# A change to a kernel

A Trainium2 kernel in raw Bass. Each change is traced through the code before it is run; then its result is given, and at the end why.

## The inputs

From the reference program:

~~~python
D_MODEL = 1024
BATCH = 1
SEQ = 512
DEPTH = 1
MIX_WIDTH = D_MODEL
ATTN_WIDTH = MIX_WIDTH // 2
POOL_WIDTH = MIX_WIDTH - ATTN_WIDTH
N_DIFF_HEADS = 4
DIFF_HEAD_DIM = ATTN_WIDTH // (2 * N_DIFF_HEADS)
DIFF_VALUE_DIM = 2 * DIFF_HEAD_DIM
ROT_DIM = DIFF_HEAD_DIM // 4
ROPE_THETA = 500000.0
Q_BLOCK = 128
POOL_WINDOWS = (2, 4, 8, 16)
N_POOL_GROUPS = len(POOL_WINDOWS)
POOL_GROUP_DIM = POOL_WIDTH // N_POOL_GROUPS
IN_COLS = 3 * ATTN_WIDTH + POOL_WIDTH
N_EXPERT_GROUPS = 4
EXPERTS_PER_GROUP = 8
N_EXPERTS = N_EXPERT_GROUPS * EXPERTS_PER_GROUP
TOP_K_IN_GROUP = 2
D_EXPERT = D_MODEL // 2
MOE_BLOCK = 128
RMS_EPS = 1e-6
N_MOD = 6
DEPTH_2 = 2
F32 = jnp.float32
GDN_HEADS = 6
GDN_DK = 64
GDN_DV = 64
GDN_CONV = 5
GDN_CHUNK = 64
GDN_QK_W = GDN_HEADS * GDN_DK
GDN_W = GDN_HEADS * GDN_DV
GDN_QKV_W = 2 * GDN_QK_W + GDN_W
MLA_HEADS = 6
MLA_NOPE = 64
MLA_ROPE = 32
MLA_V = 64
MLA_Q_RANK = 192
MLA_KV_RANK = 128
MLA_QBLOCK = 128
ROPE_THETA_2 = 10000.0
RWKV_HEADS = 4
def setup_inputs(seed=0):
    out = dict(first_inputs(seed))
    for name, value in second_inputs(seed + 1).items():
        if name != "x":
            out[name + "_2"] = value
    return out
def setup_inputs(seed=0):
    import zlib
    import numpy as np
    out = dict(_drawn_inputs(seed))
    spreads = {}
    factors = {'norm1_g': 8.0,
     'lambda_q1': 64.0,
     'lambda_k1': 7.563,
     'lambda_q2': 5.569,
     'lambda_k2': 8.0,
     'subln_g': 8.0,
     'pool_scale': 3.464,
     'norm2_g': 7.787,
     'b_router_group': 8.0,
     'b_router_expert': 8.0,
     'gdn_norm_g_2': 6.115,
     'mla_q_norm_g_2': 8.0,
     'mla_kv_norm_g_2': 8.0,
     'rwkv_w2_2': 3.186,
     'rwkv_a0_2': 3.741,
     'rwkv_k_k_2': 6.19,
     'rwkv_k_a_2': 5.74,
     'rwkv_ln_g_2': 6.559,
     'rwkv_ln_b_2': 7.101,
     'final_norm_g_2': 8.146}
    for name, (base, spread) in spreads.items():
        noise = np.random.default_rng([zlib.crc32(name.encode()), seed]).standard_normal(out[name].shape)
        drawn = base * np.exp(spread * noise) if base else spread * noise
        out[name] = jnp.asarray(drawn.astype(out[name].dtype))
    for name, factor in factors.items():
        out[name] = (out[name] * factor).astype(out[name].dtype)
    return out
~~~

## The kernel

This version passes the check below. Parts that the changes do not touch are left out, as marked.

~~~python
from contextlib import ExitStack
import numpy as np
import concourse.bass as bass
from concourse import mybir
F32 = mybir.dt.float32
I32 = mybir.dt.int32
U32 = mybir.dt.uint32
ALU = mybir.AluOpType
ACT = mybir.ActivationFunctionType
AX = mybir.AxisListType
P = 128
T = 512
D = 1024
KD = D // P
TT = T // P
UNIT = 4096
SLOTS = 6
EPS = 1e-6
HEADS, HD = 4, 64
N_EXP, FE = 32, 512
# ... lines 21 to 24 left out
N_BLK = N_EXP + N_MORE
# ... lines 26 to 40 left out
N_CN = _cols(CN, [("ident", 128), ("ones", 128), ("blk", 128), ("rotA", 128), ("cosA", 512), ("sinA", 512),
# ... lines 42 to 60 left out
def take(eng, sem, value=1):
    eng.wait_ge(sem, value)
    eng.sem_clear(sem)
class Count:
    def __init__(self, eng, sem):
        self.eng, self.sem, self.n = eng, sem, 0
# ... lines 67 to 74 left out
        self.eng, self.sem, self.n = eng, sem, 0
# ... lines 76 to 89 left out
def build(nc, xT_d, par1, row1, cn, invcnt, w_ada, w_in, w_pool, w_out, w_rg, w_re, w_gate, w_up, w_down,
          w2, out):
    ctx = ExitStack()
    with ctx:
# ... lines 94 to 96 left out
        def sem(name):
            if name not in sems:
                sems[name] = ctx.enter_context(nc.semaphore(name))
            return sems[name]
# ... lines 101 to 110 left out
        first_only = ("silu_c", "raw_ready", "v_ready", "u_ready", "qk_ready", "mix_ready", "x_mixed", "router_loaded",
                      "pool_w_loaded", "scores_done", "pooled", "params_loaded", "choices_full", "h_stored", "h_ready",
                      "x_loaded", "y_stored", "routed", "y_summed")
# ... lines 114 to 121 left out
        xT = sb("xT", [P, KD, T])
        hT = sb("hT", [P, KD, T])
        ARENA = 39300
        arena = sb("arena", [P, ARENA])
        ring = arena[:, 0:SLOTS * UNIT].rearrange("p (s n) -> p s n", s=SLOTS)
# ... lines 127 to 131 left out
        work = arena[:, SLOTS * UNIT:SLOTS * UNIT + 13000]
        banks = ctx.enter_context(nc.psum_tensor("bank", [P, 8, 512], F32))
        bank = [banks[:, i, :] for i in range(8)]
        for_act = [sem(f"for_act{i}") for i in range(8)]
        for_dve = [sem(f"for_dve{i}") for i in range(8)]
        bank_free = [sem(f"bank_free{i}") for i in range(8)]
        slot_full = [sem(f"slot_full{i}") for i in range(SLOTS)]
        slot_free = [sem(f"slot_free{i}") for i in range(SLOTS)]
# ... lines 140 to 145 left out
        ident, ones, blk = const("ident"), const("ones"), const("blk")
# ... lines 147 to 163 left out
        ar = Area()
        qkT = ar(8, T)
        v_tok = ar(TT, 512)
        u_pad = ar(4, T + 2 * POOL_PAD)
        att0 = ar.at
        raw = ar(2, T)
        rtmp = ar(2, T)
        ar.at = att0
# ... lines 172 to 177 stand in the diff
        sq = sb("sq", [P, 2, T])
        rs = sb("rs", [P, T])
        gs = sb("gs", [P, 2, 8])
        mixT = hT
        lgT = sq[0:36, 0, :]
        pool_w = sb("pool_w", [P, 4, P])
        w_router = sb("w_router", [P, KD, 36])
        stat = small[:, 32:48].rearrange("p (a b) -> p a b", a=2)
# ... lines 186 to 210 left out
        M12, Ms = am(2, TT, N_EXP), am(TT, N_EXP)
        M1, M2 = M12[:, 0], M12[:, 1]
        posn, prod, prod12 = am(TT, N_EXP), am(TT, N_EXP), am(2, TT, N_EXP)
        nblk, ends, base = am(N_EXP), am(N_EXP), am(N_EXP)
        before = am(TT, N_EXP)
        dst_f, more_f = am(2, TT), am(MORE)
        more_t = am(N_MORE, N_EXP)
# ... lines 218 to 231 left out
        out_at = len(units) - 2
        N1 = len(units)
        assert N1 % SLOTS == 0
        def slot(n, k=8):
            return ring[:, n % SLOTS, :].rearrange("p (k n) -> p k n", k=k)
# ... lines 237 to 282 left out
        R_k = [sq[:, d, :].rearrange("p (s t n) -> p s t n", s=2, t=TT) for d in range(2)]
# ... lines 284 to 318 left out
            return r_wa[:, 0, :] if i == 6 else (r_r, r_k, r_v)[i // 2][:, i % 2, :]
        rx = Area(0, arena, 2 * UNIT)
        r_bt, r_kmt = rx(2, 2, T), rx(2, 2, T)
        r_ktok = [rx(TT, P) for _ in range(2)]
        r_BT, r_Bn = [rx(T) for _ in range(2)], [rx(T) for _ in range(2)]
        r_X = [mix[:, 3 + d, :] for d in range(2)]
        la = Area(W0, arena, ARENA)
        m_cq, m_ckv, m_kr, m_tmp = la(2, T), la(1, T), la(1, T), la(2, T)
# ... lines 327 to 332 stand in the diff
        m_gate = la(8, T)
        GATED = (0, 1, 2, 6, 7, 3, 4, 5)
        def sp_second(sp):
            take(sp, sem("go_sp"))
            with sp.Fori(0, LAYERS) as l:
                def unit(n):
                    take(sp, slot_free[n % 2])
# ... lines 340 to 352 stand in the diff
                unit(6)
                take(sp, sem("go_sp"))
                uq = w2["mla_w_uq"][bass.ds(l, 1)]
                sp.dma_start(m_wuq[:, 0, :], uq[:, 0:P, :].rearrange("a k n -> k (a n)")).then_inc(sem("small_w_full"), 16)
                sp.dma_start(m_wuq[0:64, 1, :], uq[:, P:192, :].rearrange("a k n -> k (a n)")).then_inc(sem("small_w_full"), 16)
# ... lines 358 to 371 stand in the diff
                    if tiles:
                        pe.wait_ge(sem("tiles_full"), k + 1)
                    m = pe.matmul(bank[b][lo:lo + w, :], slot2(n)[:, k, c:c + w], hT[:, k, :], start=(k == 0), stop=(k == KD - 1))
                if tiles:
                    pe.sem_clear(sem("tiles_full"))
                return m
            def ts(t):
# ... lines 379 to 384 left out
            def norm_over_heads(i=0):
                j = i % 2
                take(pe, bank_free[6 + j])
                take(pe, sem(f"sq_full{j}"))
                pe.matmul(bank[6 + j][:, :], blk, sq[:, j, :], start=True, stop=True).then_inc(for_act[6 + j], 1)
# ... lines 390 to 690 left out
            def sumsq_tile(i):
                if i == 0:
                    take(pe, bank_free[1])
                take(pe, sem(f"sq_full{i % 2}"))
                last = i == KD - 1
                pe.matmul(bank[1][:, :], ones, sq[:, i % 2, :], start=(i == 0), stop=last)\
                  .then_inc(for_act[1] if last else sem(f"sq_free{i % 2}"), 1)
            with pe.Fori(0, LAYERS) as l:
                for i in range(9):
# ... lines 700 to 711 left out
                    if 1 <= i < 7:
                        j = i - 1
                        take(pe, bank_free[RS_BANK[j]])
                        take(pe, sem(f"sq_full{j % 2}"))
                        pe.matmul(bank[RS_BANK[j]][:, :], blk, sq[:, j % 2, :], start=True, stop=True).then_inc(sem(f"sq_free{j % 2}"), 1)
                    if i == 6:
# ... lines 718 to 723 left out
                        for f in range(2):
                            m = pe.matmul(bank[2 + 3 * f][:, 64:112], ones[half(f), :], g_g[half(f)].rearrange("p t c -> p (t c)"),
# ... lines 726 to 772 left out
                sumsq(4, 2, 0, rows=[P, 64])
                sumsq(6, 1, 0)
# ... lines 775 to 800 left out
                raw_full.clear()
                for t in range(TT):
                    take(pe, bank_free[6 + t % 2])
                    pe.matmul(bank[6 + t % 2][:, 0:384], m_ckv[:, 0, ts(t)],
                              m_wukv.rearrange("p (h x) -> p h x", h=MH)[:, :, 64:128], start=True, stop=True)\
                      .then_inc(for_act[6 + t % 2], 1)
                gate(6, 6)
                gate(7, 7)
# ... lines 809 to 826 stand in the diff
                            take(pe, bank_free[6 + hp % 2])
                        for kt in range(TT):
                            for e in range(2):
                                m = pe.matmul(bank[6 + hp % 2][64 * e:64 * e + 64, ts(q)],
                                              m_vtok[:, kt, (2 * hp + e) * 64:(2 * hp + e + 1) * 64], m_wT[:, p % 2, e, ts(kt)],
                                              start=(kt == 0), stop=(kt == TT - 1))
                        m.then_inc(for_dve[6 + hp % 2] if q == TT - 1 else sem("turned_used"), 1)
                pe.sem_clear(sem("probs_ready"))
                pe.sem_clear(sem("turned_ready"))
                for m_ in range(8):
                    n, b = 8 + m_ // 4, 4 + m_ % 4
                    if m_ % 4 == 0:
                        take(pe, slot_full[n % 2], 16)
                    take(pe, bank_free[b])
                    for i, k in enumerate(GATED):
                        if m_ == 0:
                            pe.wait_ge(sem("tiles_full"), i + 1)
                        m = pe.matmul(bank[b][:, :], slot2(n)[:, k, (m_ % 4) * P:(m_ % 4 + 1) * P], mix[:, k, :],
                                      start=(i == 0), stop=(i == KD - 1))
# ... lines 846 to 854 stand in the diff
                chain(act.activation(dst, src, func, **kw))
                act.sem_inc(bank_free[b], 1)
            def meet():
                act.sem_inc(sem("act_here"), 1)
                take(act, sem("go_act"))
            def square(src, j, rows=P):
                take(act, sem(f"sq_free{j}"))
                act.activation(sq[0:rows, j, :], src, ACT.Square).then_inc(sem(f"sq_full{j}"), 1)
            def root(b, scale, last=0, eps=eps_col, bias=None):
# ... lines 864 to 867 left out
                act.sem_inc(sem(f"sq_free{last}"), 1)
                kw = {} if bias is None else {"bias": bias}
                act.activation(rs[:], rs[:], ACT.Exp, scale=-0.5, **kw).then_inc(sem("rs_full"), 1)
            def roots(n, src, buf, scale, bias=lambda i: None):
                def logarithm(i):
                    move(6 + i % 2, buf(i), bank[6 + i % 2][:, :], ACT.Ln, bias=eps_col, scale=scale)
                    act.sem_inc(sem(f"sq_free{i % 2}"), 1)
# ... lines 875 to 886 left out
            def squares():
                for i in range(KD):
                    act.wait_ge(sem("x_tiles"), i + 1)
                    square(xT[:, i, :], i % 2)
# ... lines 891 to 908 left out
            with act.Fori(0, LAYERS) as l:
                for i in range(9):
# ... lines 911 to 915 left out
                    if i % 3 == 2:
                        act.sem_inc(slot_free[(i // 3) % 2], 1)
# ... lines 918 to 921 left out
                    if i == 5:
# ... lines 923 to 925 left out
                        act.activation(g_ln, g_ln, ACT.Ln, bias=ones[:, 0:1]).then_inc(sem("func_full"), 1)
                        for j in range(4):
                            length(j)
                    if i == 6:
                        for j in range(4, 6):
                            act.wait_ge(sem(f"sq_free{j % 2}"), 1)
# ... lines 932 to 984 left out
                act.sem_inc(slot_free[0], 1)
                norm_in.wait()
                for i in range(2):
                    take(act, sem(f"sq_free{i}"))
                    act.activation(sq[:, i, :], r_k[:, i, :], ACT.Square, scale=par2("k_k", i)).then_inc(sem(f"sq_full{i}"), 1)
# ... lines 990 to 994 left out
                for i in range(2):
                    move(6 + i, r_X[i], bank[6 + i][:, :], ACT.Ln, bias=eps_col, scale=1.0)
                    act.sem_inc(sem(f"sq_free{i}"), 1)
# ... lines 998 to 1031 left out
                act.sem_inc(slot_free[1], 1)
# ... lines 1033 to 1066 left out
                def length_out(i):
                    move(6 + i % 2, g_rs_out[:, i, :], bank[6 + i % 2][:, :], ACT.Ln, bias=eps_col, scale=1.0 / 64)
                    act.sem_inc(sem(f"sq_free{i % 2}"), 1)
# ... lines 1070 to 1083 left out
                for i in range(2):
                    move(6 + i, r_kr[:, 0, i, 0], bank[6 + i][:, :], ACT.Ln, bias=const2("eps_ln"), scale=1.0 / 64)
                    act.sem_inc(sem(f"sq_free{i}"), 1)
# ... lines 1087 to 1097 left out
                act.sem_inc(slot_free[1], 1)
# ... lines 1099 to 1101 left out
                move(4, m_tmp[:, 0, :], bank[4][:, :], ACT.Ln, bias=eps_col, scale=1.0 / 192)
                act.sem_inc(sem("sq_free1"), 1)
                square(m_ckv[:, 0, :], 0)
                move(6, m_tmp[:, 1, :], bank[6][:, :], ACT.Ln, bias=eps_col, scale=1.0 / 128)
                act.sem_inc(sem("sq_free0"), 1)
                exponentials(2, lambda i: m_tmp[:, i, :])
                def gate(i, b):
                    move(b, m_gate[:, i, :], bank[b][:, :], ACT.Silu)
                    act.sem_inc(sem("gate_full"), 1)
                    if i % 4 == 3:
                        act.sem_inc(slot_free[(6 + i // 4) % 2], 1)
# ... lines 1113 to 1124 left out
                    move(6 + t % 2, m_vtok[:, t, :], bank[6 + t % 2][:, 0:384])
                gate(6, 6)
                gate(7, 7)
                n = MH * TT
                for i in range(n + 4):
                    if i < n:
                        act.wait_ge(sem("maxima_ready"), i + 1)
                        chain(act.activation(m_pr[:, i % 4, :], bank[i % 4][:, :], ACT.Exp, bias=m_st[:, i % 4, 0:1],
# ... lines 1133 to 1140 stand in the diff
                        act.sem_inc(sem("turned_ready"), 1)
                act.sem_clear(sem("maxima_ready"))
                take(act, sem("turned_used"), n // 2)
# ... lines 1144 to 1149 stand in the diff
            def meet():
                pool.sem_inc(sem("pool_here"), 1)
                take(pool, sem("go_pool"))
            meet()
            with pool.Fori(0, LAYERS) as l:
                take(pool, sem("tok_full"), 2)
                for ht in range(3):
                    for d in range(2):
# ... lines 1158 to 1177 left out
                        chain(pool.tensor_tensor(KM, KM, r_k[:, ct, :], ALU.mult))
                    chain(pool.tensor_tensor(r_bon[ct], r_kmt[:, ct, 0], r_kmt[:, ct, 1], ALU.add))
                    for e in range(2):
                        chain(pool.tensor_tensor(r_bt[:, ct, e], r_bt[:, ct, e], r_kk[:, ct, :], ALU.mult))
                        pool.sem_inc(sem("r_km_full"), 1)
                sa_full.clear()
                meet()
                take(pool, sem("kr_full"))
# ... lines 1186 to 1191 stand in the diff
                chain.wait()
                take(dve, sem("act_here"))
                take(dve, sem("pool_here"))
                for name in ("go_act", "go_pool") + (("go_sp",) if sp else ()):
                    dve.sem_inc(sem(name), 1)
            def times_rs(dst, src, col=None):
                take(dve, sem("rs_full"))
                if col is None:
# ... lines 1200 to 1212 left out
            with dve.Fori(0, LAYERS) as l:
# ... lines 1214 to 1496 left out
                chain(dve.scalar_tensor_tensor(m_cq[:, 0, :], m_cq[:, 0, :], par2("qn_g"), m_tmp[:, 0, :], ALU.mult, ALU.mult))
                chain(dve.scalar_tensor_tensor(m_cq[0:64, 1, :], m_cq[0:64, 1, :], par2("qn_g", 1)[0:64], m_tmp[0:64, 0, :], ALU.mult, ALU.mult))
                dve.sem_inc(sem("latent_in_full"), 1)
                take(dve, sem("rs_full"), 2)
                chain(dve.scalar_tensor_tensor(m_ckv[:, 0, :], m_ckv[:, 0, :], par2("kvn_g"), m_tmp[:, 1, :], ALU.mult, ALU.mult))
                dve.sem_inc(sem("latent_in_full"), 1)
                rot = slice(64, 96)
                def rotate(x, b, j):
                    take(dve, for_dve[b])
                    chain(dve.tensor_tensor(m_tmp[rot, j, :], bank[b][rot, :], sinM[rot, :], ALU.mult))
                    dve.sem_inc(bank_free[b], 1)
                    chain(dve.tensor_tensor(x, x, cosM[rot, :], ALU.mult))
                    chain(dve.tensor_tensor(x, x, m_tmp[rot, j, :], ALU.add))
# ... lines 1510 to 1548 left out
                        dve.sem_inc(sem("probs_ready"), 1)
                dve.sem_clear(sem("exps_ready"))
                gated(5, 6)
                for m_ in range(8):
                    b = 4 + m_ % 4
                    take(dve, for_dve[b])
                    chain(dve.tensor_tensor(xT[:, m_, :], xT[:, m_, :], bank[b][:, :], ALU.add))
                    dve.sem_inc(sem("x_tiles"), 1)
# ... lines 1557 to 1563 stand in the diff
                                             ALU.mult).then_inc(sem("tiles_full"), 1)
                chain(dve.memset(small[:, 100:101], 0.0))
                dve.sem_inc(sem("rs_free"), 1)
                dve.sem_inc(sem("par_free"), 1)
                chain.reset()
# ... lines 1569 to 1579 stand in the diff
                    src = w[0].rearrange("(i j) d n -> i j d n", j=1 if e_j is None else 2)
                    src = src[bass.ds(e, 1), 0 if e_j is None else e_j]
                    c = 1 if i < 2 else 2
                    src = src.rearrange("a (c p k) n -> p (a c) (k n)", c=c, p=P)
                    sp.dma_start(slot(ring_at + i, c), src).then_inc(slot_full[ring_at + i], 16)
            with sp.Fori(0, N_EXP // 2) as pair:
                for j in range(2):
                    expert_weights(j, pair, 3 * j)
            sp.wait_ge(sem("routed"), 2)
            n_more = sp.value_load(meta[0:1, N_MORE:MORE], min_val=0, max_val=N_MORE)
            with sp.Fori(0, N_MORE) as m:
                with sp.If(m < n_more):
                    expert = sp.value_load(meta[0:1, bass.ds(m, 1)], min_val=0, max_val=N_EXP - 1)
                    expert_weights(None, expert, 0)
            sp.wait_ge(sem("y_stored"), 1)
            for t in range(TT):
                sp.dma_start(y_tok[:, t], y_d[2 * t * P:2 * (t + 1) * P, :].rearrange("(p k) d -> p k d", k=2))\
                  .then_inc(slot_full[2 + t], 16)
            sp.dma_start(c2, w2["cn"]).then_inc(sem("const2_full"), 16)
            sp_second(sp)
        @block.gpsimd
        def _(pool):
            for b in range(8):
                pool.sem_inc(bank_free[b], 1)
            for s in range(SLOTS):
                pool.sem_inc(slot_free[s], 1)
            for name in ("rs_free",):
                pool.sem_inc(sem(name), 1)
            for j in range(2):
# ... lines 1609 to 1611 left out
                pool.sem_inc(sem(f"sq_free{j}"), 1)
                pool.sem_inc(sem(f"probs_free{j}"), 1)
                pool.sem_inc(sem(f"wgt_free{j}"), 1)
                pool.sem_inc(sem(f"wT_free{j}"), 1)
            pool.memset(u_pad, 0.0).then_inc(sem("pad_zero"), 1)
            pool.wait_ge(sem("scores_done"), 1)
            for g in range(4):
                pool.dma_start(inv_c[:, g, :], invcnt[g:g + 1, :].to_broadcast([P, T])).then_inc(sem("inv_loaded"), 16)
            pchain = Chain(pool, sem("pool_chain"))
            pool.wait_ge(sem("pooled"), 1)
# ... lines 1622 to 1627 stand in the diff
            pool.wait_ge(sem("routed"), 1)
            for k in range(2):
                for t in range(TT):
                    pool.indirect_dma_start(
                        slot_d, bass.IndirectOffsetOnAxis(ap=dest[:, k, t:t + 1], axis=0), rows[:, k, t, :], None,
                        bounds_check=N_BLK * CAP - 1, oob_is_err=False).then_inc(sem("slot_table"), 16)
            pool.wait_ge(sem("slot_table"), 16 + 16 * 2 * TT)
            for c in range(2):
# ... lines 1636 to 1642 left out
            def gather(j, block):
                take(pool, sem(f"x_free{j}"))
                pchain(pool.tensor_copy(cur[j], info_of(block)))
# ... lines 1646 to 1651 left out
            def scatter(j, block):
                pchain(pool.tensor_copy(cur_y[j], info_of(block)))
# ... lines 1654 to 1657 left out
            def scattered(j, number):
                pool.wait_ge(sem("rows_stored"), number * 16)
                pool.sem_inc(sem(f"yb_free{j}"), 1)
# ... lines 1661 to 1668 left out
            pchain.reset()
            with pool.Fori(0, N_EXP // 2 - 2) as pair:
                for j in range(2):
                    gather(j, 2 * pair + 4 + j)
                    scattered(j, 2 * pair + 1 + j)
                    scatter(1 - j, 2 * pair + 1 + j)
                    gathered(j, 2 * pair + 5 + j)
                pchain.reset()
# ... lines 1677 to 1683 stand in the diff
            with pool.Fori(0, N_MORE) as m:
                with pool.If(m < n_more):
                    gather(0, m + N_EXP)
                    gathered(0, m + N_EXP + 1)
# ... lines 1688 to 1697 stand in the diff
                    take(pe, sem(f"sq_full{(n0 + i) % 2}"))
                    r = P if rows is None else rows[i]
                    m = pe.matmul(bank[b][:, :], mat[0:r, :], sq[0:r, (n0 + i) % 2, :], start=(i == 0), stop=(i == tiles - 1))
                    if i < tiles - 1:
                        m.then_inc(sem(f"sq_free{(n0 + i) % 2}"), 1)
                m.then_inc(for_act[b], 1)
            pe.wait_ge(sem("params_loaded"), 16 * 3)
            pe.wait_ge(sem("silu_c"), 1)
            def mod_products(u):
                take(pe, slot_full[ada_at[u] % SLOTS], 16)
# ... lines 1708 to 1717 left out
                    take(pe, bank_free[7])
                for m in range(4):
                    col = 4 * (u % 4) + m
                    mm = pe.matmul(bank[7][:, col:col + 1], mod_rows[:, u % 2, m * P:(m + 1) * P], quarters, start=True, stop=True)
                if u % 4 == 3:
                    mm.then_inc(for_dve[7], 1)
            def mod_pair(n):
                for u in (4 + 2 * n, 5 + 2 * n):
# ... lines 1726 to 1737 stand in the diff
                for m in range(4):
                    i = n * 4 + m
                    b = 2 + i % 2
                    take(pe, bank_free[b])
                    for k in range(KD):
                        if n == 0 and m == 0:
                            pe.wait_ge(sem("h_ready"), k + 1)
                        mm = pe.matmul(bank[b][:, :], slot(s)[:, k, m * P:(m + 1) * P], hT[:, k, :],
# ... lines 1746 to 1754 left out
                pe.sem_inc(slot_free[s], 1)
# ... lines 1756 to 1758 left out
            s = in_at[2] % SLOTS
# ... lines 1760 to 1768 left out
            pe.sem_inc(slot_free[s], 1)
            mod_pair(2)
            s = in_at[3] % SLOTS
# ... lines 1772 to 1780 left out
            pe.sem_inc(slot_free[s], 1)
# ... lines 1782 to 1820 left out
                    values(i - 3)
            for h in range(HEADS):
                sumsq(h % 2, 1, h)
            pe.wait_ge(sem("pool_w_loaded"), 16)
            for g in range(4):
                b = 2 + g % 2
                take(pe, bank_free[b])
                pe.wait_ge(sem("pooled"), g + 1)
# ... lines 1829 to 1839 stand in the diff
                    take(pe, slot_full[s], 16)
                b = 4 + i % 4
                take(pe, bank_free[b])
                for k in range(KD):
# ... lines 1844 to 1854 stand in the diff
            for k in range(KD):
                pe.wait_ge(sem("h_ready"), KD + k + 1)
                mm = pe.matmul(bank[0][0:36, :], w_router[:, k, :], hT[:, k, :], start=(k == 0), stop=(k == KD - 1))
            mm.then_inc(for_act[0], 1)
            def turn_h(t):
                for c in range(2):
                    b = 1 + c
                    take(pe, bank_free[b])
                    for k in range(4):
# ... lines 1864 to 1875 left out
            pe.matmul(bank[0][:, 0:TT * N_EXP], const("lt"), chosen, start=True, stop=True)
            pe.matmul(bank[0][:, TT * N_EXP:2 * TT * N_EXP], ones, chosen, start=True, stop=True).then_inc(for_dve[0], 1)
# ... lines 1878 to 1895 left out
            def turn_hidden(j):
                take(pe, sem(f"hid_full{j}"))
                take(pe, bank_free[1])
                for f in range(2):
                    mm = pe.transpose(bank[1][:, f * P:(f + 1) * P], hid[:, j, f:FE // 2:2], ident)
                mm.then_inc(for_dve[1], 1)
            def down(j, ring_at):
                take(pe, slot_full[ring_at + 2], 16)
                take(pe, sem(f"hidT_full{j}"))
                take(pe, bank_free[6 + j])
                for f in range(4):
                    for c in range(2):
                        mm = pe.matmul(bank[6 + j][c * CAP:(c + 1) * CAP, :], hidT[:, j, f % 2, f // 2, :],
                                       slot(ring_at + 2, 4)[:, f, c * HALF:(c + 1) * HALF], start=(f == 0), stop=(f == 3))
                mm.then_inc(for_act[6 + j], 1)
            turn_inputs(0)
            turn_inputs(1)
            gate_up(0, 0)
            with pe.Fori(0, N_EXP // 2 - 1) as pair:
                for j in range(2):
                    gate_up(1 - j, 3 * (1 - j))
# ... lines 1917 to 1926 stand in the diff
                with pe.If(m < n_more):
                    turn_inputs(0)
                    gate_up(0, 0)
                    turn_hidden(0)
                    down(0, 0)
            for d in range(KD + 1):
                b = d % 4
# ... lines 1934 to 1937 left out
                            pe.wait_ge(sem("y_summed"), t + 1)
                        mm = pe.transpose(bank[b][:, t * P:(t + 1) * P], y_tok[:, t, 0, d * P:(d + 1) * P], ident)
                    mm.then_inc(for_dve[b], 1)
                for j in range(2):
                    if d == 0:
                        take(pe, bank_free[4 + j])
                    else:
# ... lines 1945 to 1951 stand in the diff
            act.dma_start(p1[:], par1).then_inc(sem("params_loaded"), 16)
            act.dma_start(c_sb[:], cn).then_inc(sem("params_loaded"), 16)
            act.dma_start(r1[:], row1.to_broadcast([P, N_R1])).then_inc(sem("params_loaded"), 16)
            act.dma_start(pool_w[:], w_pool[0].rearrange("g c d -> c g d")).then_inc(sem("pool_w_loaded"), 16)
            act.dma_start(w_router[:, :, 0:4], w_rg[0].rearrange("(k p) n -> p k n", p=P)).then_inc(sem("router_loaded"), 16)
            act.dma_start(w_router[:, :, 4:36], w_re[0].rearrange("(k p) n -> p k n", p=P)).then_inc(sem("router_loaded"), 16)
            act.wait_ge(sem("params_loaded"), 48)
# ... lines 1959 to 1961 left out
            def squares(src, tiles, n0=0):
                for i in range(tiles):
                    j = (n0 + i) % 2
                    take(act, sem(f"sq_free{j}"))
                    act.activation(sq[:, j, :], src(i), ACT.Square).then_inc(sem(f"sq_full{j}"), 1)
            def inverse_root(b, scale, last=1):
                take(act, for_act[b])
                chain(act.activation(rs[:], bank[b][:, :], ACT.Ln, bias=eps_col, scale=scale))
                act.sem_inc(bank_free[b], 1)
                act.sem_inc(sem(f"sq_free{last}"), 1)
                act.activation(rs[:], rs[:], ACT.Exp, scale=-0.5).then_inc(sem("rs_ready"), 1)
            def mod_moved(u):
                b = 6 * (u % 2)
                take(act, for_act[b])
                chain(act.activation(mod_rows[:, u % 2, :], bank[b][:, :], ACT.Copy))
# ... lines 1977 to 1987 stand in the diff
                act.activation(hT[:, k, :], hT[:, k, :], ACT.Identity, bias=mod[:, k:k + 1]).then_inc(sem("h_ready"), 1)
            for i in range(8):
                b = 2 + i % 2
                take(act, for_act[b])
                if i >= 2:
                    act.wait_ge(sem("qk_ready"), i - 1)
                chain(act.activation(raw[:, i % 2, :], bank[b][:, :], ACT.Copy))
                act.sem_inc(bank_free[b], 1)
                act.sem_inc(sem("raw_ready"), 1)
                if i % 4 == 3:
                    mod_moved(4 + i // 2 - 1)
                    mod_moved(5 + i // 2 - 1)
# ... lines 2000 to 2005 left out
            mod_moved(8)
            mod_moved(9)
# ... lines 2008 to 2014 left out
            mod_moved(10)
            mod_moved(11)
            steps = [(h, q) for h in range(HEADS) for q in range(TT)]
            def exps(i):
                take(act, sem(f"probs_free{i % 2}"))
                for c in range(2):
                    b = 2 * (i % 2) + c
                    take(act, sem(f"max_full{i % 2}{c}"))
                    chain(act.activation(probs[:, i % 2, c, :], bank[b][:, :], ACT.Exp,
# ... lines 2024 to 2051 left out
            rs_head = lambda h: probs[:, h // 2, h % 2, :]
            for h in range(HEADS + 1):
                if h < HEADS:
                    take(act, sem(f"sq_free{h % 2}"))
                    act.activation(sq[:, h % 2, :], mixT[:, h, :], ACT.Square).then_inc(sem(f"sq_full{h % 2}"), 1)
                if h > 0:
# ... lines 2058 to 2061 left out
                    act.sem_inc(sem(f"sq_free{j}"), 1)
            for h in range(HEADS):
                act.activation(rs_head(h), rs_head(h), ACT.Exp, scale=-0.5).then_inc(sem("rs_ready"), 1)
            for g in range(4):
# ... lines 2066 to 2068 left out
                act.sem_inc(sem("mix_ready"), 1)
            act.dma_start(pool_w[:].rearrange("p a b -> p (a b)").bitcast(I32), w2["positions"].to_broadcast([P, T]))\
               .then_inc(sem("const2_full"), 16)
            for i in range(KD):
                act.wait_ge(sem("x_mixed"), i + 1)
                take(act, sem(f"sq_free{i % 2}"))
                act.activation(sq[:, i % 2, :], xT[:, i, :], ACT.Square).then_inc(sem(f"sq_full{i % 2}"), 1)
# ... lines 2076 to 2097 left out
            def gated(j, ring_at):
# ... lines 2099 to 2102 left out
                act.sem_inc(slot_free[ring_at], 1)
                act.sem_inc(sem(f"sg_full{j}"), 1)
            def downed(j, ring_at):
                take(act, sem(f"yb_free{j}"))
                take(act, for_act[6 + j])
                chain(act.activation(Yb[j], bank[6 + j][:, :], ACT.Copy))
                act.sem_inc(bank_free[6 + j], 1)
                act.sem_inc(slot_free[ring_at + 2], 1)
                act.sem_inc(sem(f"y_full{j}"), 1)
            gated(0, 0)
            chain.reset()
            with act.Fori(0, N_EXP // 2 - 1) as pair:
                for j in range(2):
# ... lines 2116 to 2123 stand in the diff
            n_more = act.value_load(meta[0:1, N_MORE:MORE], min_val=0, max_val=N_MORE)
            with act.Fori(0, N_MORE) as m:
                with act.If(m < n_more):
                    gated(0, 0)
                    downed(0, 0)
                    chain.reset()
            act.sem_inc(sem("act_here"), 1)
            for k, table in enumerate((sinM, cosM)):
                chain(act.activation(table[0:QK_M], hT[0:QK_M, 2 + k, :], ACT.Copy))
            for k in range(KD):
                act.wait_ge(sem("x_moe"), k + 1)
                for j, kw in ((0, {}), (1, {"scale": par("final_g", k)})):
                    take(act, sem(f"sq_free{j}"))
                    act.activation(sq[:, j, :], xT[:, k, :], ACT.Square, **kw).then_inc(sem(f"sq_full{j}"), 1)
# ... lines 2138 to 2145 left out
        def _(dve):
# ... lines 2147 to 2166 left out
            def normed(which, n):
                dve.wait_ge(sem("rs_ready"), n)
                for k in range(KD):
                    dve.scalar_tensor_tensor(hT[:, k, :], xT[:, k, :], gs[:, which, k:k + 1], rs[:],
# ... lines 2171 to 2195 left out
            def combine(i):
                take(dve, sem(f"probs_full{i % 2}"))
                st = stat[:, i % 2, :]
                pr = probs[:, i % 2]
# ... lines 2200 to 2212 left out
            for h in range(HEADS):
                dve.wait_ge(sem("rs_ready"), 2 + h)
                dve.scalar_tensor_tensor(mixT[:, h, :], mixT[:, h, :], subln, probs[:, h // 2, h % 2, :], ALU.mult,
                                         ALU.mult).then_inc(sem("mix_ready"), 1)
# ... lines 2217 to 2225 left out
                chain(dve.tensor_tensor(pool_a[:, into, 0:T], src[:, lo:lo + T], inv_c[:, g, :], ALU.mult))
                chain(dve.tensor_tensor(pool_a[:, into, 0:T], pool_a[:, into, 0:T],
                                        u_pad[:, g, POOL_PAD:POOL_PAD + T], ALU.subtract))
                dve.tensor_copy(u_pad[:, g, 0:T], pool_a[:, into, 0:T]).then_inc(sem("pooled"), 1)
                dve.wait_ge(sem("pooled"), g + 1)
            for m in range(8):
                take(dve, for_dve[4 + m % 4])
                chain(dve.scalar_tensor_tensor(xT[:, m, :], bank[4 + m % 4][:, :], mod[:, 16 + m:17 + m], xT[:, m, :],
                                               ALU.mult, ALU.add))
                dve.sem_inc(bank_free[4 + m % 4], 1)
                dve.sem_inc(sem("x_mixed"), 1)
            normed(1, 6)
            take(dve, for_dve[0])
            bias = r1[:, 256:292].rearrange("p (a b) -> p a b", a=1).to_broadcast([P, TT, 36])
            chain(dve.tensor_tensor(lg, bank[0][:, 0:TT * 36].rearrange("p (a b) -> p a b", a=TT), bias, ALU.add))
            dve.sem_inc(bank_free[0], 1)
            iota = const("iota").rearrange("p (a b) -> p a b", a=1)
            def first_max(vals, n, hot, mx):
                chain(dve.tensor_reduce(mx, vals, AX.X, ALU.max))
                chain(dve.tensor_tensor(rt_t[:, :, 0:n], vals, mx.to_broadcast([P, TT, n]), ALU.is_lt))
                chain(dve.scalar_tensor_tensor(rt_t[:, :, 0:n], rt_t[:, :, 0:n], 100.0,
# ... lines 2247 to 2283 left out
            chain.mark(dve.tensor_copy(posn, bank[0][:, 0:TT * N_EXP].rearrange("p (t e) -> p t e", t=TT)))
            chain(dve.tensor_copy(before, bank[0][:, TT * N_EXP:2 * TT * N_EXP].rearrange("p (t e) -> p t e", t=TT)))
# ... lines 2286 to 2293 left out
            chain(dve.tensor_tensor_scan(ends, ones[:, 0:N_EXP], nblk, 0.0, ALU.mult, ALU.add))
# ... lines 2295 to 2297 left out
            chain(dve.tensor_scalar(base, base, float(CAP), float((N_EXP - 1) * CAP), ALU.mult, ALU.add))
            over_t = lambda v: v.rearrange("p (o e) -> p o e", o=1).to_broadcast([P, TT, N_EXP])
# ... lines 2300 to 2302 left out
            chain(dve.tensor_tensor(prod12, M12, posn.rearrange("p (o t) e -> p o t e", o=1).to_broadcast([P, 2, TT, N_EXP]), ALU.mult))
# ... lines 2304 to 2306 left out
            m_iota = const("iota")[:, 0:N_MORE].rearrange("p (m o) -> p m o", o=1).to_broadcast([P, N_MORE, N_EXP])
            m_ends = ends.rearrange("p (o e) -> p o e", o=1).to_broadcast([P, N_MORE, N_EXP])
            chain(dve.tensor_tensor(more_t, m_ends, m_iota, ALU.is_le))
            chain(dve.tensor_reduce(more_f[:, 0:N_MORE].rearrange("p (m o) -> p m o", o=1), more_t, AX.X, ALU.add))
            chain(dve.tensor_scalar(more_f[:, 0:N_MORE], more_f[:, 0:N_MORE], float(N_EXP - 1), None, ALU.min))
            chain(dve.tensor_copy(more_f[:, N_MORE:MORE], ends[:, N_EXP - 1:N_EXP]))
# ... lines 2313 to 2338 left out
            def hidden(j, block, ring_at):
# ... lines 2340 to 2345 left out
                dve.sem_inc(slot_free[ring_at + 1], 1)
# ... lines 2347 to 2357 left out
            with dve.Fori(0, N_EXP // 2 - 1) as pair:
# ... lines 2359 to 2364 left out
            hidden(1, N_EXP - 1, 3)
# ... lines 2366 to 2368 left out
            with dve.Fori(0, N_MORE) as m:
                with dve.If(m < n_more):
                    turned(0)
                    hidden(0, m + N_EXP, 0)
# ... lines 2373 to 2378 left out
            for m in range(8):
                take(dve, for_dve[m % 4])
                chain(dve.scalar_tensor_tensor(xT[:, m, :], bank[m % 4][:, :], mod[:, 40 + m:41 + m], xT[:, m, :],
# ... lines 2382 to 2389 left out
            for name in ("go_act", "go_pool", "go_sp"):
# ... lines 2391 to 2400 left out
            for k in range(KD):
                dve.scalar_tensor_tensor(hT[:, k, :], xT[:, k, :], gs[:, 0, k:k + 1], rs[:], ALU.mult, ALU.mult)\
                   .then_inc(sem("tiles_full"), 1)
            dve.wait_ge(sem("rs_full"), 2)
            for k in range(KD):
                chain(dve.scalar_tensor_tensor(xT[:, k, :], xT[:, k, :], par("final_g", k), rs_final, ALU.mult, ALU.mult))
# ... lines 2407 to 2409 left out
def constants():
# ... lines 2411 to 2414 left out
    put("ones", np.ones((P, P), np.float32))
# ... lines 2416 to 2421 left out
    cos, sin = np.ones((P, T), np.float32), np.zeros((P, T), np.float32)
    R = np.zeros((P, P), np.float32)
# ... lines 2424 to 2465 left out
    R = np.zeros((QK_M, QK_M), np.float32)
# ... lines 2467 to 2518 left out
~~~

## The check

Each version is built for the chip and then run in the instruction-level simulator with its race detector on. The run must end, and the outputs must be finite and agree with the reference within bounds. A version can fail by a data race, a semaphore race, a deadlock, NaN or inf, wrong values, a read of memory that it has not written, or a refusal by the build. The simulator fills memory that was never written with NaN and refuses most reads of bytes that still belong to an earlier tile. The race detector takes semaphore waits and drains, with what follows from them, as order. Queue order serves between TensorE's matmuls and transposes, except in the row-tile case below; on another engine it does not order a compute instruction's write after an earlier compute instruction's read, whatever the distance. It also counts as data races, when nothing orders them, two engines on one PSUM bank and 32-partition quadrant, reads included; two matmuls from different row tiles of one tiling mode into one bank and quadrant; and two Pool instructions in which different Q7 cores both read or both write the same 16 partitions, the cores being counted from each operand's start partition. A wait on an engine's compute instruction covers its earlier compute instructions. Most reads of SBUF or PSUM bytes last written under another tensor's name are refused, padding included.

## Change 1, to the kernel above

~~~diff
--- before.py
+++ after.py
@@ -172,6 +172,7 @@
         probs = ar(2, 2, T)
         wgt = ar(2, T)
         wTq = ar(2, T)
+        x_sum = probs[:, 0, 0, :]
         mod_rows = wTq
         inv_c = work[:, 0:4 * T].rearrange("p (a b) -> p a b", a=4)
         pool_a = work[:, 4 * T:4 * T + 2 * (T + 16)].rearrange("p (a b) -> p a b", a=2)
@@ -327,6 +328,7 @@
         m_q, m_k = la(MH, T), la(MH, T)
         m_vtok = la(TT, 384)
         m_pr = la(4, T)
+        m_sum = m_tmp[:, 0, :]
         m_wT = la(2, 2, T)
         m_st = la(4, 4)
         m_wuq, m_wukv = la(2, 576), la(768)
@@ -340,13 +342,14 @@
                     src, c, w = (w_in2, *UNITS2[n]) if n < 8 else (w_out2, 512 * (n - 8), 512)
                     src = src[bass.ds(l, 1), :, c:c + w].rearrange("a (k p) n -> p (a k) n", p=P)
                     sp.dma_start(slot2(n), src).then_inc(slot_full[n % 2], 16)
+                unit(0)
                 take(sp, sem("par_free"))
                 sp.dma_start(p2, w2["par"][bass.ds(l, 1)].rearrange("a p n -> p (a n)")).then_inc(sem("par_full"), 16)
                 sp.dma_start(row2, w2["row"][bass.ds(l, 1), :].to_broadcast([P, 24])).then_inc(sem("par_full"), 16)
                 for lo, name in ((0, "rwkv_w2"), (64, "rwkv_a2")):
                     sp.dma_start(r_w[lo:lo + 64], w2[name][bass.ds(l, 1)].rearrange("a e k n -> k (a e) n"))\
                       .then_inc(sem("small_w_full"), 16)
-                for n in range(5):
+                for n in range(1, 5):
                     unit(n)
                 take(sp, sem("ring_free"))
                 unit(5)
@@ -358,14 +361,13 @@
                 sp.dma_start(m_wukv, w2["mla_w_ukv"][bass.ds(l, 1)].rearrange("a k n -> k (a n)")).then_inc(sem("small_w_full"), 16)
                 for n in range(7, 10):
                     unit(n)
-                take(sp, sem("go_sp"))
             out_tiles = out.rearrange("(k p) t -> p k t", p=P)
             for k in range(KD):
                 sp.wait_ge(sem("tiles_full"), k + 1)
                 sp.dma_start(out_tiles[:, k, :], hT[:, k, :]).then_inc(sem("out_stored"), 16)
             sp.sem_clear(sem("tiles_full"))
             sp.wait_ge(sem("out_stored"), 16 * KD)
-        def pe_second(pe, sumsq):
+        def pe_second(pe, sumsq, add_lengths):
             def column(b, n, c, w, rows=None, tiles=False):
                 lo = 0 if rows is None else rows
                 for k in range(KD):
@@ -809,18 +811,18 @@
                 take(pe, sem("mla_q_full"), MH)
                 take(pe, sem("mla_k_full"), MH)
                 n = MH * TT
-                for i in range(n + 3):
+                for i in range(n + 4):
                     if i < n:
                         h, q = 2 * (i // 8) + i % 2, (i % 8) // 2
                         take(pe, bank_free[i % 4])
                         pe.matmul(bank[i % 4][:, :], m_q[0:QK_M, h, ts(q)], m_k[0:QK_M, h, :], start=True,
                                   stop=True).then_inc(for_dve[i % 4], 1)
-                    if 2 <= i < n + 2:
-                        j = i - 2
+                    if 3 <= i < n + 3:
+                        j = i - 3
                         pe.wait_ge(sem("probs_ready"), j + 1)
                         to_tokens(4 + j % 2, m_pr[:, j % 4, :])
-                    if i >= 4 and i % 2 == 0:
-                        p = (i - 4) // 2
+                    if i >= 5 and i % 2 == 1:
+                        p = (i - 5) // 2
                         hp, q = p // TT, p % TT
                         pe.wait_ge(sem("turned_ready"), 2 * p + 2)
                         if q == 0:
@@ -846,9 +848,7 @@
                     m.then_inc(for_dve[b], 1)
                     if m_ == 0:
                         pe.sem_clear(sem("tiles_full"))
-                    else:
-                        sumsq_tile(m_ - 1)
-                sumsq_tile(KD - 1)
+                add_lengths(m_sum)
         def act_second(act, chain):
             def move(b, dst, src, func=ACT.Copy, **kw):
                 take(act, for_act[b])
@@ -1133,8 +1133,8 @@
                                              scale=QK_M ** -0.5, accum_out=m_st[:, i % 4, 1:2]))
                         act.sem_inc(bank_free[i % 4], 1)
                         act.sem_inc(sem("exps_ready"), 1)
-                    if 2 <= i < n + 2:
-                        j = i - 2
+                    if 3 <= i < n + 3:
+                        j = i - 3
                         if j >= 4:
                             act.wait_ge(sem("turned_used"), j // 2 - 1)
                         move(4 + j % 2, m_wT[:, (j // 2) % 2, j % 2, :], bank[4 + j % 2][:, :])
@@ -1144,6 +1144,15 @@
                 squares()
                 root(1, 1.0 / D, last=1)
                 chain.reset()
+        def add_squares(pool, chain, total):
+            for i in range(KD - 1):
+                take(pool, sem(f"sq_full{i % 2}"))
+                if i > 0:
+                    chain(pool.tensor_tensor(total, sq[:, 0, :] if i == 1 else total, sq[:, i % 2, :], ALU.add))
+                    pool.sem_inc(sem(f"sq_free{i % 2}"), 1)
+                if i == 1:
+                    pool.sem_inc(sem("sq_free0"), 1)
+            pool.sem_inc(sem("sum_full"), 1)
         def pool_second(pool):
             pool.sem_inc(sem("par_free"), 1)
             chain = Chain(pool, sem("pool_chain"))
@@ -1186,6 +1195,7 @@
                 for h in range(MH):
                     chain(pool.tensor_copy(m_k[64:96, h, :], m_kr[64:96, 0, :]))
                 pool.sem_inc(sem("k_rot_full"), 1)
+                add_squares(pool, chain, m_sum)
                 chain.reset()
         def dve_second(dve, chain):
             def meet(sp=True):
@@ -1557,7 +1567,6 @@
                     dve.sem_inc(bank_free[b], 1)
                     if m_ % 4 == 3:
                         dve.sem_inc(slot_free[(8 + m_ // 4) % 2], 1)
-                dve.sem_inc(sem("go_sp"), 1)
                 take(dve, sem("rs_full"))
                 for k in range(KD):
                     dve.scalar_tensor_tensor(hT[:, k, :], xT[:, k, :], par2("next_g", k), rs[:], ALU.mult,
@@ -1569,11 +1578,10 @@
         block = ctx.enter_context(nc.Block())
         @block.sync
         def _(sp):
+            sp.dma_start(xT[:], xT_d.rearrange("(k p) t -> p k t", p=P)).then_inc(sem("x_loaded"), 16)
             for n, u in enumerate(units):
                 take(sp, slot_free[n % SLOTS])
                 sp.dma_start(slot(n), u).then_inc(slot_full[n % SLOTS], 16)
-                if n == 0:
-                    sp.dma_start(xT[:], xT_d.rearrange("(k p) t -> p k t", p=P)).then_inc(sem("x_loaded"), 16)
             def expert_weights(e_j, e, ring_at):
                 for i, (w, k) in enumerate(((w_gate, 8), (w_up, 8), (w_down, 4))):
                     take(sp, slot_free[ring_at + i])
@@ -1622,6 +1630,8 @@
             pchain(pool.memset(info, NO_SLOT))
             pool.dma_start(slot_d.rearrange("r c -> (r c)").rearrange("(s n) -> s n", s=P), info.rearrange("p b c -> p (b c)")).then_inc(sem("slot_table"), 16)
             pool.wait_ge(sem("slot_table"), 16)
+            pool.wait_ge(sem("mix_ready"), 8)
+            add_squares(pool, pchain, x_sum)
             pool.wait_ge(sem("h_stored"), 16 * TT)
             for j in range(2):
                 pchain(pool.memset(X[j], 0.0))
@@ -1677,7 +1687,6 @@
             for i in range(N_EXP - 3, N_EXP):
                 scattered((i + 1) % 2, i)
                 scatter(i % 2, i)
-            scattered(1, N_EXP)
             pchain.reset()
             pool.wait_ge(sem("routed"), 2)
             n_more = pool.value_load(meta[0:1, N_MORE:MORE], min_val=0, max_val=N_MORE)
@@ -1688,10 +1697,17 @@
                     scatter(0, m + N_EXP)
                     scattered(0, m + N_EXP + 1)
                     pchain.reset()
+            scattered(1, N_EXP)
             pool.sem_inc(sem("y_stored"), 1)
             pool_second(pool)
         @block.tensor
         def _(pe):
+            def add_lengths(total):
+                take(pe, bank_free[1])
+                take(pe, sem("sum_full"))
+                pe.matmul(bank[1][:, :], ones, total, start=True, stop=False)
+                take(pe, sem(f"sq_full{(KD - 1) % 2}"))
+                pe.matmul(bank[1][:, :], ones, sq[:, (KD - 1) % 2, :], start=False, stop=True).then_inc(for_act[1], 1)
             def sumsq(b, tiles, n0, mat=ones, rows=None):
                 take(pe, bank_free[b])
                 for i in range(tiles):
@@ -1726,12 +1742,12 @@
                     mod_products(u)
                     if u > 4:
                         mod_columns(u - 1)
+            sumsq(1, KD, 0)
             for u in range(4):
                 mod_products(u)
                 if u > 0:
                     mod_columns(u - 1)
             mod_columns(3)
-            sumsq(1, KD, 0)
             for n in range(2):
                 s = in_at[n] % SLOTS
                 take(pe, slot_full[s], 16)
@@ -1829,11 +1845,6 @@
                 pe.matmul(bank[b][:, :], pool_w[:, g, :], u_pad[:, g, 0:T], start=True,
                           stop=True).then_inc(for_act[b], 1)
             pe.wait_ge(sem("mix_ready"), 8)
-            take(pe, bank_free[1])
-            def sumsq_mixed(i):
-                take(pe, sem(f"sq_full{i % 2}"))
-                pe.matmul(bank[1][:, :], ones, sq[:, i % 2, :], start=(i == 0), stop=(i == KD - 1))\
-                  .then_inc(for_act[1] if i == KD - 1 else sem(f"sq_free{i % 2}"), 1)
             for i in range(KD):
                 s = (out_at + i // 4) % SLOTS
                 if i % 4 == 0:
@@ -1844,11 +1855,9 @@
                     mm = pe.matmul(bank[b][:, :], slot(s)[:, k, (i % 4) * P:(i % 4 + 1) * P], mixT[:, k, :],
                                    start=(k == 0), stop=(k == KD - 1))
                 mm.then_inc(for_dve[b], 1)
-                if i >= 1:
-                    sumsq_mixed(i - 1)
                 if i == 4:
                     pe.sem_inc(slot_free[out_at % SLOTS], 1)
-            sumsq_mixed(KD - 1)
+            add_lengths(x_sum)
             pe.sem_inc(slot_free[(out_at + 1) % SLOTS], 1)
             pe.wait_ge(sem("router_loaded"), 32)
             take(pe, bank_free[0])
@@ -1917,10 +1926,11 @@
                     turn_hidden(j)
                     turn_inputs(j)
                     down(j, 3 * j)
+            turn_hidden(0)
+            down(0, 0)
             gate_up(1, 3)
-            for j in range(2):
-                turn_hidden(j)
-                down(j, 3 * j)
+            turn_hidden(1)
+            down(1, 3)
             pe.wait_ge(sem("routed"), 2)
             n_more = pe.value_load(meta[0:1, N_MORE:MORE], min_val=0, max_val=N_MORE)
             with pe.Fori(0, N_MORE) as m:
@@ -1945,7 +1955,7 @@
                         take(pe, sem(f"sq_full{j}"))
                         pe.matmul(bank[4 + j][:, :], ones, sq[:, j, :], start=(d == 1), stop=(d == KD))\
                           .then_inc(for_dve[5] if d == KD and j == 1 else sem(f"sq_free{j}"), 1)
-            pe_second(pe, sumsq)
+            pe_second(pe, sumsq, add_lengths)
         @block.scalar
         def _(act):
             chain = Chain(act, sem("act_chain"))
@@ -1977,11 +1987,11 @@
                 act.sem_inc(bank_free[b], 1)
                 act.sem_inc(slot_free[ada_at[u] % SLOTS], 1)
                 act.sem_inc(sem(f"wT_full{u % 2}"), 1)
-            for u in range(4):
-                mod_moved(u)
             act.wait_ge(sem("x_loaded"), 16)
             squares(lambda i: xT[:, i, :], KD)
             inverse_root(1, 1.0 / D)
+            for u in range(4):
+                mod_moved(u)
             act.wait_ge(sem("mod_ready"), 1)
             for k in range(KD):
                 act.wait_ge(sem("scaled"), k + 1)
@@ -2116,8 +2126,8 @@
                     gated(1 - j, 3 * (1 - j))
                     downed(j, 3 * j)
                 chain.reset()
+            downed(0, 0)
             gated(1, 3)
-            downed(0, 0)
             downed(1, 3)
             chain.reset()
             act.wait_ge(sem("routed"), 2)
~~~

### Trace

1. The hunks in order.
- `x_sum = probs[:, 0, 0, :]` and `m_sum = m_tmp[:, 0, :]` are new views.
- `sp_second`: `unit(0)` moves ahead of `take(sp, sem("par_free"))`, and the last `take(sp, sem("go_sp"))` of the layer goes.
- `pe_second` takes `add_lengths`. The attention skew grows from 2 to 3 on PE and ACT (`m_pr`, banks 0-7, `probs_ready`, `turned_ready`). The final `sumsq_tile` calls become `add_lengths(m_sum)`.
- `add_squares` is new on Pool (`sq`, `sq_full`, `sq_free`, new `sum_full`), called in `pool_second` and in the first part.
- `dve_second` loses `dve.sem_inc(sem("go_sp"), 1)`.
- The `xT` load goes first on SP. PE and ACT do the first `sumsq(1, KD, 0)` before the `mod` work.
- `scattered(1, N_EXP)` moves behind the `N_MORE` loop.
- `sumsq_mixed` becomes `add_lengths(x_sum)`.
- The last expert pair is reordered on PE and ACT: `down(0, 0)` and `downed(0, 0)` now precede `gate_up(1, 3)` and `gated(1, 3)`.

2. Is `x_sum` free when Pool writes it? `probs[:, 0, 0, :]` holds `rs_head(0)`, read by DVE in the `subln` product that increments `mix_ready`. Pool waits `mix_ready` >= 8, which is four DVE plus four ACT increments, so that read is complete. Pool's first write is at i = 1, both operands in `sq`, so no unwritten bytes of `x_sum` are read. The next user of the arena on the visible path is routing, behind `normed(1, 6)`, which needs `rs_ready` 6 and therefore PE's read of `x_sum`. Closed.

3. Do the `sq` counts balance? Start: `sq_free0` = `sq_free1` = 1. ACT takes `sq_free0` for tiles 0, 2, 4, 6; Pool returns it at i = 1 (for tile 0), 2, 4, 6. ACT takes `sq_free1` for 1, 3, 5, 7; Pool returns it at 1, 3, 5, and `inverse_root` (or `root`, `last=1`) returns it after PE has read tile 7. Four against four, twice. The matmul over `total` has `start=True, stop=False`, and the one over `sq[:, 1, :]` has `start=False, stop=True`, on bank 1. The operands are SBUF tiles on partitions 0-127, legal for Pool. Closed.

4. Can Pool take a `sq_full` meant for PE? In the first part, `mix_ready` 8 follows all four head sums on PE. In a layer, Pool gets there after `take(pool, sem("kr_full"))`. The line that raises `kr_full` is not printed. `rotate` is defined after DVE's `take(dve, sem("rs_full"), 2)`, which follows `sumsq(6, 1, 0)`, so nothing printed contradicts the order. `m_tmp[rot, j, :]` is last used by DVE ahead of its `x_tiles` increments; ACT's squares follow these, and Pool follows ACT. No fault found.

5. Skew, n = 24. At i = 3 PE turns j = 0; at i = 5 it does p = 0, which needs `turned_ready` 2, and ACT moved j = 1 at its i = 4. Middle: ACT's exponential i = 8 overwrites `m_pr[:, 0]`, whose reader j = 4 was moved by ACT at i = 7. Last: PE i = 27 gives p = 11 and needs 24, which ACT reaches at i = 26, j = 23. For ACT j = 4 at i = 7 the wait is `turned_used` >= 1, given by PE at i = 5. Closed.

6. Start of the kernel: `xT` is loaded before any unit, ACT waits `x_loaded`, squares, and `inverse_root` takes `for_act[1]`. PE runs `sumsq` before `mod_products(0)`, matching ACT's `mod_moved` order. No cycle.

7. Expert tail: PE `down(0, 0)` needs `hidT_full0` from DVE, and ACT's `gated(1, 3)` now follows `downed(0, 0)`. DVE has `hidden(1, N_EXP - 1, 3)` between left-out lines. Whether it raises `hidT_full0` before that call is not printed. If it came after, there would be a cycle; this stays open and is not assumed. `scattered(1, N_EXP)` waits 512 later; inside the loop `m + 33` times 16 demands the total, so the later wait is already met. Buffer 1 of `Yb` is not used in that loop. No printed fault.

8. `unit(0)` moved: SP takes `slot_free[0]`, which DVE raises at m_ = 3, after PE's last read of unit 8. The small weights still wait for `par_free`, raised after the final `rs_full`. Closed for the next layer.

9. What else did the removed `take(sp, sem("go_sp"))` hold back? After the last layer SP runs `sp.wait_ge(sem("tiles_full"), k + 1)` and stores `hT[:, k, :]`. The intended increments are DVE's final `.then_inc(sem("tiles_full"), 1)` on the `hT` writes. But `tiles_full` is also used within the layer: PE at m_ = 0 does `pe.wait_ge(sem("tiles_full"), i + 1)` for the eight `GATED` tiles and then `pe.sem_clear(sem("tiles_full"))`. So it counts 1 to 8 for the mixed tiles before the clear.

10. How early can SP get there in the last layer? Its last take is `slot_free[1]` for `unit(9)`, raised by ACT's `gate(7, 7)`, which stands before the attention loop. `unit(8)` needs `slot_free[0]`, raised at `gate(3, ...)`. After issuing unit 9 SP waits for no DMA and leaves the loop. It then stands at `tiles_full` >= 1 during the attention, while that count belongs to the gated tiles.

11. The count must reach 8 before PE clears it, since PE itself waits for i + 1 = 8. Those increments satisfy SP's waits too. Before, DVE raised `go_sp` only after all eight residual adds, each behind PE's matmuls. m_ = 1 and later follow the clear on PE's queue, so SP could not see the old count. Now nothing orders PE's clear with SP's waits, and two sets of increments can meet them.

12. Consequences: SP stores the layer's old `hT` to `out`, and those DMA reads are unordered against DVE's later writes of `hT`. SP's own `sem_clear` may also strike PE's count. The first conflict is on the semaphore, at the gated count and PE's clear; the `hT` overwrite comes only after `rs_full`, later.

13. Ranking: the `tiles_full` fault is present on every schedule, because SP's last gate precedes the attention. The expert tail of step 7 is only a possibility. The data race on `hT` and wrong output follow the semaphore race. The forecast is a semaphore race on `tiles_full`.

Verdict before the run: it fails with a semaphore race (chance of passing: 4 in 100).

### Result

The version failed with a data race.

~~~text
RaceCondition: Single-core race (core 0)
WRITE(arena) without proper synchronization with prior op READ(arena) which is PE instruction #465, but this WRITE is only synchronized with PE instructions through #464. The current op is SDMA packets on HWDGE queue of SP (qSPDynamicHW) engines 0,1,2,3,4,5,6,7,8,9,10,11,12,13,14,15 (#23 on engine 0).
Prior Instruction I-1682 :  PE Matmult out=[dt.float32@bank_set+2560:[[4096, 128], [1, 512]]] in=[dt.float32@hT_set:[[4096, 128], [1, 512]], dt.float32@arena_set+16512:[[39300, 128], [1, 128]]] start_tensor_calc=True stop_tensor_calc=False tile_size=(128, 128) tile_position=(0, 0) 
Current Instruction I-134 :  SP DMACopy out=[dt.float32@arena_set+16384:[[39300, 128], [1, 4096]], R64[SP_bcreg0_lo:SP_bcreg0_hi]] in=[dt.float32@w_up_set:R[SP_tmp_129][[4096, 128], [1, 4096]], R64[SP_bcreg0_lo:SP_bcreg0_hi]] queue=qSPDynamicHW mode=Copy oob_is_err=True cce_op=AluOpType.bypass single_packet=False ant_dge_precooked=True  update:S[slot_full4]+=16
~~~

## Trying a fix

SP's `w_up` load into `slot_full4` (arena 16384) overwrites PE's read at 16512: slot 4, k = 0, column 128, output 2560 in bank 5, hence the output projection's i = 1 on `mixT`. Its wait covers PE only through #464, the end of i = 0. At `if i == 4:`, `pe.sem_inc` is no completion signal; PE has waited only for `bank_free[4]`, which follows product 0. The removed `sumsq_mixed(i - 1)` waited for tile 3's square, hence product 3. The release must follow product 3; at i = 7, `bank_free[7]` supplies that. Slot 5's release stays covered by tile 7's `sq_full`. Separately, steps 9 to 12 correctly expose SP to the gated `tiles_full`; the last layer's otherwise untaken `par_free` can hold SP back.

~~~diff
--- before.py
+++ after.py
@@ -362,4 +362,5 @@
                 for n in range(7, 10):
                     unit(n)
+            take(sp, sem("par_free"))
             out_tiles = out.rearrange("(k p) t -> p k t", p=P)
             for k in range(KD):
@@ -1856,5 +1857,5 @@
                                    start=(k == 0), stop=(k == KD - 1))
                 mm.then_inc(for_dve[b], 1)
-                if i == 4:
+                if i == 7:
                     pe.sem_inc(slot_free[out_at % SLOTS], 1)
             add_lengths(x_sum)
~~~

At i = 7 PE has taken the `bank_free[7]` raised after product 3, so all reads of slot 4 precede its release. After the layers, `par_free` has one printed raise left, DVE's last, which follows PE's clear and the final `hT` writes; a left-out taker would deadlock SP. The expert tail of step 7 remains the main risk, with the overlapping scatters before `scattered(1, N_EXP)` behind it. A pass is more likely than not. Chance of passing: 72 in 100.

The patched version passed the check.

The run confirms that both edits together pass, with no deadlock at the expert tail or at `take(sp, sem("par_free"))`; the patched version was not run on a chip. The slot edit cures the race; the release of slot 4 moves to the last pass, i = 7, and still precedes the release of slot 5. The `tiles_full` edit was not tested alone. It gives up the overlap of the first output stores with DVE's last `hT` writes, while the early `unit(0)` stays.

## Why change 1 failed

By the Trainium skill's PSUM page, a sequencer semaphore op fires once earlier instructions are dispatched, not when they complete. The bare `pe.sem_inc` therefore proves only what PE has already waited for. At i = 4, `take(pe, slot_full[s], 16)` waits for a load and says nothing about the matmuls of i = 0 to 3.

Before the change, the order went through `sq_full1`: ACT squared tile 3 after `x_mixed` 4, which DVE raised after taking `for_dve[7]` from the i = 3 product.

On a chip queued matmuls could read overwritten weights, by the same page's rule; not run.

The trace in hindsight. No step tested the removed `sumsq_mixed` calls against the increment beneath them. Steps 2 and 3 check only `x_sum`, the `sq` counts, the matmul flags and operand legality. Step 2 calls routing the next user of the arena, but `ring` is `arena[:, 0:SLOTS * UNIT]`, and SP's expert loads can write it before `rs_ready` 6; the passing run found no fault in what the step says of the bytes of `x_sum`, whose place in the arena rests on left-out lines. The diff context printed the increment directly below the removed lines, and ACT's `act.wait_ge(sem("x_mixed"), i + 1)` showed what they proved.

Step 13 ranked wrongly, since this load comes before the second part. Steps 9 to 12 look sound on the code, but the failing run stopped earlier, so the `tiles_full` race was never seen in a run.

Step 7 left a cycle at the expert tail open; the patched version keeps that order and ended. Its remark that the later 512 wait is already met holds only if the loop body ran.

To carry over. When waits are taken out of an engine's queue, also as part of other work, list what each removed wait proved about that engine's earlier instructions, and check every later bare `sem_inc` that stands for their completion against the waits that remain before it.
